# A change to a kernel

A Trainium2 kernel in raw Bass. Each change is traced through the code before it is run; then its result is given, and at the end why.

## The inputs

From the reference program:

~~~python
D_MODEL = 1024
BATCH = 1
SEQ = 1024
DEPTH = 1
DEC_BATCH = 1
DEC_SEQ = 32
PAST_LEN = 128
CHUNK = 64
PLE_DIM = 256
MIX_WIDTH = D_MODEL
CONV_CH = MIX_WIDTH // 2
POOL_CH = MIX_WIDTH - CONV_CH
CONV_K = 31
POOL_WINDOWS = (2, 4, 8, 16)
N_POOL_GROUPS = len(POOL_WINDOWS)
POOL_GROUP = POOL_CH // N_POOL_GROUPS
POOL_HIST = max(POOL_WINDOWS) - 1
IN_COLS = 2 * CONV_CH + POOL_CH
N_EXPERT_GROUPS = 4
EXPERTS_PER_GROUP = 8
N_EXPERTS = N_EXPERT_GROUPS * EXPERTS_PER_GROUP
TOP_K = 2
D_EXPERT = D_MODEL // 2
DISPATCH_BLOCK = 128
EPS = 1e-6
kernel_name = "hybrid_conv_pool_hmoe_stream_step"
~~~

The reference program's inputs, by name, type and shape:

~~~text
x_prompt: float32 [1, 1024, 1024]
x_sample: float32 [1, 32, 1024]
state_conv: float32 [1, 1, 30, 512]
state_pool: float32 [1, 1, 15, 512]
p_prompt: float32 [1, 1, 1024, 256]
p_sample: float32 [1, 1, 32, 256]
g_mix: float32 [1, 1024]
w_in: float32 [1, 1024, 1536]
w_dw: float32 [1, 31, 512]
b_dw: float32 [1, 512]
g_conv_ln: float32 [1, 512]
b_conv_ln: float32 [1, 512]
w_pw: float32 [1, 512, 512]
b_pw: float32 [1, 512]
w_pool: float32 [1, 4, 128, 128]
pool_scale: float32 [1, 512]
w_out: float32 [1, 1024, 1024]
g_ffn: float32 [1, 1024]
w_route_group: float32 [1, 1024, 4]
b_route_group: float32 [1, 4]
w_route_expert: float32 [1, 1024, 32]
b_route_expert: float32 [1, 32]
w_exp_gate: float32 [1, 32, 1024, 512]
w_exp_up: float32 [1, 32, 1024, 512]
w_exp_down: float32 [1, 32, 512, 1024]
g_ple: float32 [1, 1024]
w_ple_gate: float32 [1, 1024, 1024]
b_ple_gate: float32 [1, 1024]
w_ple_proj: float32 [1, 256, 1024]
g_final: float32 [1024]
~~~

## The kernel

This version passes the check below. Parts that the changes do not touch are left out, as marked.

~~~python
from contextlib import ExitStack
import concourse.bass as bass
from concourse import mybir
F32, F32R = mybir.dt.float32, mybir.dt.float32r
BF16, I32 = mybir.dt.bfloat16, mybir.dt.int32
ACT, ALU, AX = mybir.ActivationFunctionType, mybir.AluOpType, mybir.AxisListType
P = 128
D, SEQ, DEC, CH = 1024, 1024, 32, 512
PLE, TAPS, POOL_HIST, POOL_GROUPS = 256, 31, 15, 4
CONV_HIST = TAPS - 1
GROUPS, PER_GROUP, D_EXP = 4, 8, 512
EXPERTS = GROUPS * PER_GROUP
EPS = 1e-6
KD = D // P
KE = D_EXP // P
KC = CH // P
GAP = 32
SAMPLE = SEQ + GAP
TILES = (SAMPLE + DEC + P - 1) // P
ROWS = TILES * P
COLS = SAMPLE + DEC
CHUNKS = 3
CHUNK_AT = (0, 384, 640, COLS)
assert GAP >= CONV_HIST
P_BDW, P_GLN, P_BLN, P_BPW, P_SCALE = TAPS, TAPS + 1, TAPS + 2, TAPS + 3, TAPS + 4
# ... lines 26 to 32 stand in the diff
PIECE = 2048
SLOTS = 3
def matmul3(pe, out, x_hi, x_lo, w_hi, w_lo, start, stop):
# ... lines 36 to 38 left out
GU, DOWN = (0, 1, 2, 3), (4, 5)
PIECES = GU + DOWN
LANDED = (32, 32, 32, 32, 16, 16)
def load_piece(eng, S, s, n, slot, e):
    if type(n) is not int or n >= 1:
        eng.wait_ge(S.raw_loaded[s], n * LANDED[s])
    if type(n) is not int:
        eng.sem_inc(S.waits_met, 1)
    if type(n) is not int or n >= 2:
        eng.wait_ge(S.w_ready[s], n - 1)
    if type(n) is not int:
        eng.sem_inc(S.waits_met, 1)
    raw = S.raw[:, slot, s, :]
    if s in GU:
        rows = slice(2 * P * s, 2 * P * s + 2 * P)
# ... lines 54 to 56 left out
    else:
        first = 2 * P * (s - DOWN[0])
# ... lines 59 to 61 left out
def copy_piece(eng, S, n, s, items):
# ... lines 63 to 65 left out
    raw = S.raw[:, n % 2, s, :] if type(n) is int else S.raw[:, bass.ds(n % 2, 1), s, :]
    copy = eng.copy if s in (0, 2, 4) else eng.tensor_copy
    copy(S.work[s][:, :], raw).then_inc(S.w_ready[s], 1)
def gather_tokens(pool, S, i):
    pool.tensor_copy(S.ids[:, :], S.item_tokens[:, bass.ds(i, 1)]).then_inc(S.ids_ready, 1)
# ... lines 71 to 77 stand in the diff
PARTS = ("g", "a", "u")
PART_AT = {"a": 0, "g": CH, "u": 2 * CH}
KH = KD // 2
HALF = D // 2
# ... lines 82 to 90 left out
VEC_TAPS = TAPS - POOL_TAPS
def front(nc, S, i):
    A_PAD, U_PAD = CONV_HIST, POOL_HIST
    x_prompt, x_sample = i["x_prompt"], i["x_sample"]
    chunk = [slice(CHUNK_AT[n], CHUNK_AT[n + 1]) for n in range(CHUNKS)]
    width = [CHUNK_AT[n + 1] - CHUNK_AT[n] for n in range(CHUNKS)]
    part = [slice(ts[0] * P, min((ts[-1] + 1) * P, COLS)) for ts in GROUP_TILES]
# ... lines 98 to 100 left out
    with ExitStack() as ctx:
        sb = lambda n, s, d=F32, at=ctx: at.enter_context(nc.sbuf_tensor(n, s, d))
        sem = lambda n: S.stack.enter_context(nc.semaphore(n))
# ... lines 104 to 172 left out
        with nc.Block() as block:
            @block.sync
            def _(sp):
# ... lines 176 to 184 left out
                def load_w(c, s):
                    if c > 0:
                        sp.wait_ge(w_split[s], c)
                    at = PART_AT[s] + c * P
                    sp.dma_start(w_raw[s][:, :, :], S.w_in[:, :, at:at + P]).then_inc(w_loaded[s], 16)
# ... lines 190 to 197 left out
                for at, part in ((0, i["w_dw"][0]), (P_BDW, i["b_dw"]), (P_GLN, i["g_conv_ln"]), (P_BLN, i["b_conv_ln"]),
                                 (P_BPW, i["b_pw"]), (P_SCALE, i["pool_scale"]), (P_CHIST, i["state_conv"][0, 0]),
                                 (P_PHIST, i["state_pool"][0, 0])):
                    sp.dma_start(rows[at:at + part.shape[0], :], part).then_inc(par_loaded, 16)
                load_w(0, "u")
                for t in range(DEEP, TILES):
                    load_x(t)
                sp.wait_ge(turned, 2 * TILES)
                sp.dma_start(w_pw[:, :, :], i["w_pw"][0].rearrange("(k p) n -> p k n", p=P)).then_inc(S.mix_w_loaded, 16)
                sp.dma_start(w_pool[:, :, :], i["w_pool"][0].rearrange("g c d -> c g d")).then_inc(S.mix_w_loaded, 16)
                for c in range(1, KC):
                    for s in PARTS:
                        load_w(c, s)
# ... lines 211 to 218 stand in the diff
                sp.dma_start(gain2[:, :], i["g_ffn"][0].partition_broadcast(P)).then_inc(row_loaded, 16)
                sp.dma_start(S.route_bias[:, 0:GROUPS], i["b_route_group"][0].partition_broadcast(P)).then_inc(row_loaded, 16)
                sp.dma_start(S.route_bias[:, GROUPS:], i["b_route_expert"][0].partition_broadcast(P)).then_inc(row_loaded, 16)
                w_view = i["w_out"][0].rearrange("(k p) n -> p k n", p=P)
                for h in range(2):
                    sp.wait_ge(z_ready["a" if h == 0 else "u"], KC * CHUNKS if h == 1 else KC * CHUNKS)
                    for k in (0, KH):
                        sp.dma_start(wo_raw[h][:, k:k + KH, :], w_view[:, k:k + KH, half(h)]).then_inc(wo_loaded[h], 16)
                sp.wait_ge(side_left, 2)
                for at, n, out in ((0, CONV_HIST, S.conv_p), (CONV_HIST, CONV_HIST, S.conv_s),
                                   (2 * CONV_HIST, POOL_HIST, S.pool_p), (2 * CONV_HIST + POOL_HIST, POOL_HIST, S.pool_s)):
                    sp.dma_start(out[0, 0], state_rows[at:at + n, :]).then_inc(S.state_stored, 16)
                def load_x2(t):
# ... lines 232 to 234 left out
                    if t < TILES - 1:
# ... lines 236 to 241 left out
                def store_h(t):
                    sp.wait_ge(h2_ready, t + 1)
                    sp.dma_start(S.h2_rows[t * P:(t + 1) * P, :], h2[t % 2][:, :]).then_inc(h2_stored[t % 2], 16)
# ... lines 245 to 257 left out
                for j in range(3):
                    sp.wait_ge(x2_stored[j], 16 * ((TILES + 2 - j) // 3))
                for j in range(2):
                    sp.wait_ge(h2_stored[j], 16 * ((TILES + 1 - j) // 2))
            @block.gpsimd
            def _(pool):
                pool.memset(S.ident[:, :], 0.0).then_inc(const_set, 1)
                pool.wait_ge(const_set, 1)
                pool.affine_select(out=S.ident[:, :], in_=S.ident[:, :], compare_op=ALU.not_equal, fill=1.0,
                                   base=0, pattern=[[-1, P]], channel_multiplier=1).then_inc(const_set, 1)
# ... lines 268 to 277 left out
                for b, tiles in enumerate(BATCHES):
                    of = slice(tiles[0], tiles[-1] + 1)
                    pool.wait_ge(mean_ready, b + 1)
                    pool.tensor_tensor(rstd[:, of], ms[:, of], S.minus_half[:, 0:len(tiles)], ALU.pow).then_inc(rstd_ready, 1)
# ... lines 282 to 291 left out
                def add_taps(count):
                    for _ in range(count):
# ... lines 294 to 298 left out
                        of = lambda q: product[q % 2][:, 0:cols.stop - cols.start]
# ... lines 300 to 303 left out
                        elif j == 0:
# ... lines 305 to 307 left out
                            pool.tensor_tensor(out, of(0), of(1), ALU.add).then_inc(product_added, 1)
                        else:
                            pool.wait_ge(product_ready, v * POOL_TAPS + j + 2)
                            pool.wait_ge(product_added, v * (POOL_TAPS - 1) + j)
                            pool.tensor_tensor(out, out, of(j + 1), ALU.add).then_inc(product_added, 1)
# ... lines 313 to 334 left out
            def _(act):
# ... lines 336 to 353 left out
                def gates(c, n):
# ... lines 355 to 358 left out
                    act.activation(sig[n][:, 0:width[n]], g_bank[:, 0:width[n]], ACT.Sigmoid).then_inc(sig_ready, 1)
# ... lines 360 to 478 left out
                def w_out_hi(j):
                    h, k = j // 2, (j % 2) * KH
                    act.wait_ge(wo_loaded[h], 32)
                    act.activation(wo_hi[:, k:k + KH, half(h)], wo_raw[h][:, k:k + KH, :], ACT.Copy).then_inc(wo_hi_ready, 1)
# ... lines 483 to 492 left out
                def o_to_hi(m, first, last):
                    if m >= 2 and first == 0:
                        act.wait_ge(out_ready, 2 * (GROUP_TILES[m - 2][-1] + 1))
                    for n in range(first, last):
                        b, q = BLOCK_ORDER[n], m * BLOCKS + n
                        act.wait_ge(o_ready, q + 1)
                        of = o_hi[m % 2][:, (b + KC) % KD, 0:part_width[m]]
# ... lines 500 to 582 left out
            def _(dve):
                def mean(b):
                    tiles = BATCHES[b]
                    of = slice(tiles[0], tiles[-1] + 1)
                    dve.wait_ge(squared, tiles[-1] + 1)
                    dve.tensor_scalar(ms[:, of], ss[:, of], 1.0 / D, EPS, ALU.mult, ALU.add).then_inc(mean_ready, 1)
# ... lines 589 to 593 left out
                def take_lo(t):
                    n = rows_of[t]
                    for j in range(2):
                        q = 2 * t + j
                        dve.wait_ge(hi_ready, q + 1)
                        at = (slice(None), slice(j * KH, (j + 1) * KH), slice(t * P, t * P + n))
                        dve.tensor_tensor(h_lo[at], turn_bank[q % 3][:, :].rearrange("p (k n) -> p k n", n=P)[:, :, 0:n],
                                          h_hi[at].bitcast(F32), ALU.subtract).then_inc(lo_ready, 1)
# ... lines 602 to 605 left out
                def gated(c, n):
# ... lines 607 to 609 left out
                    dve.tensor_tensor(a_ext[c][:, A_PAD + CHUNK_AT[n]:A_PAD + CHUNK_AT[n + 1]], a_bank[n][:, 0:width[n]],
                                      sig[n][:, 0:width[n]], ALU.mult).then_inc(a_ready, 1)
# ... lines 612 to 615 left out
                def taps(count):
                    for _ in range(count):
# ... lines 618 to 621 left out
                        at = 0 if v < KC else 512
                        acc = taps_bank[:, at:at + cols.stop - cols.start]
                        src, w = a_ext[c][:, cols.start + k:cols.stop + k], S.par[:, c, k:k + 1]
                        base = v * (VEC_TAPS - 1)
# ... lines 626 to 633 left out
                        else:
                            dve.wait_ge(conv_step, base + k)
# ... lines 636 to 663 left out
                for g in range(POOL_GROUPS):
                    dve.tensor_scalar(inv[:, g, :], count[:, :], float(2 << g), None, ALU.min).then_inc(inv_step, 1)
# ... lines 666 to 668 left out
                for g in range(POOL_GROUPS):
                    dve.tensor_scalar(inv[:, g, :], inv[:, g, :], float(2 << g), None, ALU.mult).then_inc(inv_step, 1)
# ... lines 671 to 728 left out
                def w_out_lo(j):
                    h, k = j // 2, (j % 2) * KH
                    dve.wait_ge(wo_hi_ready, j + 1)
                    dve.tensor_tensor(wo_lo[:, k:k + KH, half(h)], wo_raw[h][:, k:k + KH, :],
                                      wo_hi[:, k:k + KH, half(h)].bitcast(F32), ALU.subtract).then_inc(wo_split, 1)
                def centre(m):
                    w = part_width[m]
                    dve.wait_ge(mean_sum, m + 1)
                    dve.tensor_tensor(conv[:, :, part[m]], conv[:, :, part[m]],
                                      ln_bank[:, 0:w].unsqueeze(1).to_broadcast([P, KC, w]), ALU.subtract).then_inc(centred, 1)
# ... lines 739 to 751 left out
                def scale(m):
                    w = part_width[m]
                    dve.wait_ge(bc_ready, m + 1)
                    dve.tensor_tensor(conv[:, :, part[m]], conv[:, :, part[m]],
                                      ln_bank[:, 0:w].unsqueeze(1).to_broadcast([P, KC, w]), ALU.mult).then_inc(scaled, 1)
# ... lines 757 to 772 left out
                def mean_square(t):
                    dve.wait_ge(squared2, t + 1)
                    dve.tensor_scalar(ms2[:, t:t + 1], ss2[:, t:t + 1], 1.0 / D, EPS, ALU.mult, ALU.add).then_inc(mean2, 1)
# ... lines 776 to 850 left out
            def _(pe):
                def turn(t):
                    n = rows_of[t]
                    pe.wait_ge(norm_ready, t + 1)
                    for j in range(2):
# ... lines 856 to 858 left out
                        for k in range(j * KH, (j + 1) * KH):
                            at = (k % KH) * P
# ... lines 861 to 884 left out
                for n in range(CHUNKS):
                    for t in range(3 * n, 3 * n + 3):
                        turn(t)
                    if n == CHUNKS - 1:
                        pe.wait_ge(par_loaded, 8 * 16)
                        pe.wait_ge(lo_ready, 2 * TILES - 2)
# ... lines 891 to 894 left out
                    pe.wait_ge(lo_ready, 2 * min(3 * n + 3, TILES))
# ... lines 896 to 946 left out
                def o_products(m):
                    w = part_width[m]
                    for n, b in enumerate(BLOCK_ORDER):
# ... lines 950 to 957 left out
                        else:
# ... lines 959 to 962 left out
                            at = (b - KC) * P
# ... lines 964 to 966 left out
                def out_products(t, h):
# ... lines 968 to 974 left out
                    for k in range(KD):
                        of = slice(j * P, j * P + n)
# ... lines 977 to 979 left out
                def turn2(t, j):
# ... lines 981 to 984 left out
                    for k in range(KH):
                        at = (j * KH + k) * P
# ... lines 987 to 1009 left out
                for m, ts in enumerate(GROUP_TILES[1:], 1):
# ... lines 1011 to 1028 left out
                    out_products(ts[1], 1)
                    turn2(ts[0], 1)
# ... lines 1031 to 1033 left out
                route(TILES - 2)
                turn2(TILES - 1, 0)
                turn2(TILES - 1, 1)
                route(TILES - 1)
def routing(nc, S, ple_proj, p_prompt, p_sample):
    T, E, G, C8 = TILES, EXPERTS, GROUPS, PER_GROUP
    with ExitStack() as ctx:
        sb = lambda n, s, d=F32: ctx.enter_context(nc.sbuf_tensor(n, s, d))
        sem = lambda n: S.stack.enter_context(nc.semaphore(n))
        bias = S.route_bias
        proj_out = [sb(f"projected{j}", [P, D]) for j in range(SLOTS)]
        p_rows, proj_w = sb("p_rows", [P, T, PLE]), sb("ple_proj", [P, PLE // P, D])
        lg = sb("logits", [P, T, G + E])
        idx = sb("iota_experts", [P, E])
# ... lines 1048 to 1054 stand in the diff
        ones_b = sb("ones_b", [P, P], BF16)
        best, gsel, gw = (sb(n, [P, T]) for n in ("best", "group", "group_weight"))
        g4, g4b = sb("group_work", [P, T, G]), sb("group_onehot", [P, T, G])
# ... lines 1058 to 1062 left out
        tot, base, rank = sb("tile_totals", [P, T, E]), sb("tile_base", [P, T + 1, E]), sb("rank", [P, T, E])
        t32 = sb("t32", [P, T, E])
        limit, further = sb("block_starts", [P, MAX_BLOCKS - 1]), sb("further_blocks", [P, E, MAX_BLOCKS - 1])
        tokens_low = sb("item_tokens_low", [P, ITEMS])
# ... lines 1067 to 1069 left out
        number, ended, owner, n1 = sb("item_numbers", [P, ITEMS + 1]), sb("ended", [P, E]), sb("owner", [P, 1]), sb("n1", [P, 1])
# ... lines 1071 to 1073 left out
        ps_items = ctx.enter_context(nc.psum_tensor("ps_items", [P, 2, ITEMS], F32))
# ... lines 1075 to 1084 left out
        chain, to_exp, to_rank, ranked = sem("route_chain"), sem("to_exp"), sem("to_rank"), sem("ranked")
        to_place, placed = sem("to_place"), sem("placed")
        bc = lambda ap, shape: ap.to_broadcast(shape)
        with nc.Block() as block:
            @block.sync
            def _(sp):
# ... lines 1091 to 1097 left out
                for s in PIECES:
                    load_piece(sp, S, s, 1, 1, slice(1, 2))
# ... lines 1100 to 1103 left out
                sp.wait_ge(S.y_cleared, 16 * (ITEMS * BLOCK // P - EXPERTS * BLOCK // P) + 16)
            @block.gpsimd
            def _(pool):
                pool.memset(p_rows[:, T - 1, :], 0.0).then_inc(p_cleared, 1)
                pool.iota(idx[:, :], pattern=[[1, E]], base=0, channel_multiplier=0, allow_small_or_imprecise_dtypes=True)
                pool.iota(number[:, :], pattern=[[1, ITEMS + 1]], base=0, channel_multiplier=0,
                          allow_small_or_imprecise_dtypes=True)
                pool.iota(lane[:, :], pattern=[[1, BLOCK]], base=0, channel_multiplier=0, allow_small_or_imprecise_dtypes=True)
                pool.iota(limit[:, :], pattern=[[BLOCK, MAX_BLOCKS - 1]], base=BLOCK, channel_multiplier=0,
                          allow_small_or_imprecise_dtypes=True)
                pool.iota(own_lane[:, :], pattern=[[0, 1]], base=0, channel_multiplier=1,
# ... lines 1115 to 1121 stand in the diff
                pool.iota(first_row[:, :, T - 1], pattern=[[0, 2]], base=0, channel_multiplier=1,
                          allow_small_or_imprecise_dtypes=True)
                pool.memset(ones_b[:, :], 1.0).then_inc(made, 1)
                pool.wait_ge(made, 1)
                pool.affine_select(out=valid[:, T - 1:T], in_=valid[:, T - 1:T], compare_op=ALU.is_ge, fill=0.0,
                                   base=-GAP, pattern=[[0, 1]], channel_multiplier=1).then_inc(made, 1)
# ... lines 1128 to 1135 stand in the diff
                gather_tokens(pool, S, 0)
            @block.scalar
            def _(act):
# ... lines 1139 to 1143 left out
                def leave_proj(t):
                    if t >= SLOTS:
                        act.wait_ge(proj_stored[t % SLOTS], t // SLOTS * 16)
                    for h in range(2):
                        half = slice(h * 512, (h + 1) * 512)
# ... lines 1149 to 1170 left out
            def _(pe):
# ... lines 1172 to 1181 left out
                def project(t):
                    pe.wait_ge(p_left, t + 1)
                    for h in range(2):
                        if t > 0:
                            pe.wait_ge(proj_left, 2 * t + h - 1)
                        for k in range(KP):
                            half = slice(h * 512, (h + 1) * 512)
# ... lines 1189 to 1200 left out
                pe.matmul(ps_rank[:, :, :], tri[:, :], ohs[:, :, :], start=True, stop=True).then_inc(ranked, 1)
                for t in range(2, 6):
                    turn_p(t + 1)
# ... lines 1204 to 1210 stand in the diff
                pe.wait_ge(to_place, 2)
                pe.matmul(ps_owner[:, 0:ITEMS + 1], owners[:, :], S.ident[:, 0:ITEMS + 1], start=True, stop=True).then_inc(placed, 1)
                for t in range(6, T):
# ... lines 1214 to 1217 left out
            def _(dve):
                links = [0]
                def step(ins):
                    links[0] += 1
                    ins.then_inc(chain, 1)
                    dve.wait_ge(chain, links[0])
                tt = lambda o, a, b, op: step(dve.tensor_tensor(o, a, b, op))
                ts = lambda o, a, s1, s2, o1, o2=None: step(
                    dve.tensor_scalar(o, a, s1, s2, o1) if o2 is None else dve.tensor_scalar(o, a, s1, s2, o1, o2))
                red = lambda o, a, op: step(dve.tensor_reduce(o, a, AX.X, op))
                def argfirst(out, values, best, n, work):
                    tt(work, values, bc(best.unsqueeze(2), [P, T, n]), ALU.is_equal)
                    step(dve.scalar_tensor_tensor(work, bc(idx[:, 0:n].unsqueeze(1), [P, T, n]), -float(E), work,
                                                  ALU.add, ALU.mult))
# ... lines 1232 to 1237 stand in the diff
                argfirst(gsel[:, :], lg[:, :, 0:G], best[:, :], G, g4[:, :, :])
                tt(g4[:, :, :], lg[:, :, 0:G], bc(best[:, :].unsqueeze(2), [P, T, G]), ALU.subtract)
                dve.sem_inc(to_exp, 1)
                tt(g4b[:, :, :], bc(idx[:, 0:G].unsqueeze(1), [P, T, G]), bc(gsel[:, :].unsqueeze(2), [P, T, G]), ALU.is_equal)
                tt(e32[:, :, :, :], lg[:, :, G:].rearrange("p t (g e) -> p t g e", g=G),
                   bc(g4b[:, :, :].unsqueeze(3), [P, T, G, C8]), ALU.mult)
# ... lines 1244 to 1246 left out
                red(m1[:, :], esel[:, :, :], ALU.max)
                argfirst(eid[:, 0, :], esel[:, :, :], m1[:, :], C8, e8[:, :, :])
                tt(e8[:, :, :], bc(idx[:, 0:C8].unsqueeze(1), [P, T, C8]), bc(eid[:, 0, :].unsqueeze(2), [P, T, C8]),
                   ALU.is_equal)
                step(dve.scalar_tensor_tensor(e8b[:, :, :], e8[:, :, :], -1e30, esel[:, :, :], ALU.mult, ALU.add))
                red(m2[:, :], e8b[:, :, :], ALU.max)
                argfirst(eid[:, 1, :], e8b[:, :, :], m2[:, :], C8, e8[:, :, :])
                tt(m2[:, :], m2[:, :], m1[:, :], ALU.subtract)
                dve.sem_inc(to_exp, 1)
                for k in range(2):
                    step(dve.scalar_tensor_tensor(eid[:, k, :], gsel[:, :], float(C8), eid[:, k, :], ALU.mult, ALU.add))
# ... lines 1258 to 1262 left out
                dve.sem_inc(to_rank, 1)
# ... lines 1264 to 1288 left out
                ranks = rk[:, :, :].rearrange("p k t -> p (k t)").unsqueeze(2)
                tt(further[:, 0:2 * T, :], bc(ranks, shape), bc(limit[:, :].unsqueeze(1), shape), ALU.is_ge)
                red(blk[:, :, :].rearrange("p k t -> p (k t)"), further[:, 0:2 * T, :], ALU.add)
                step(dve.scalar_tensor_tensor(in_item[:, :, :], blk[:, :, :], -float(BLOCK), rk[:, :, :], ALU.mult, ALU.add))
                tt(item[:, :, :], osk[:, :, :], blk[:, :, :], ALU.add)
                v2 = bc(valid[:, :].unsqueeze(1), [P, 2, T])
                step(dve.scalar_tensor_tensor(item[:, :, :], item[:, :, :], 1.0, v2, ALU.add, ALU.mult))
                ts(item[:, :, :], item[:, :, :], -1.0, None, ALU.add)
                flat = lambda ap: ap.rearrange("p k t -> p (k t)").unsqueeze(2)
                tt(at_row[:, :, :], bc(lane[:, :].unsqueeze(1), [P, 2 * T, BLOCK]), bc(flat(in_item[:, :, :]), [P, 2 * T, BLOCK]),
                   ALU.is_equal)
                tt(at_item[:, :, :], bc(number[:, 0:ITEMS].unsqueeze(1), [P, 2 * T, ITEMS]),
                   bc(flat(item[:, :, :]), [P, 2 * T, ITEMS]), ALU.is_equal)
                ts(token_parts[:, :, 0, :], at_item[:, :, :], own_lane[:, :], None, ALU.mult)
                tt(token_parts[:, :, 1, :], at_item[:, :, :], bc(flat(tile_of[:, :, :]), [P, 2 * T, ITEMS]), ALU.mult)
                dve.sem_inc(to_place, 1)
                ts(ended[:, :], incl[:, :], own_lane[:, :], None, ALU.is_le)
                red(owner[:, :], ended[:, :], ALU.add)
                step(dve.tensor_copy(owners[:, :], bc(owner[:, :], [P, P])))
                dve.sem_inc(to_place, 1)
# ... lines 1309 to 1316 stand in the diff
                for s in (GU[1], GU[3], DOWN[1]):
                    copy_piece(dve, S, 0, s, None)
                step(dve.scalar_tensor_tensor(s18[:, :, :], osk[:, :, :], float(BLOCK), rk[:, :, :], ALU.mult, ALU.add))
# ... lines 1320 to 1323 left out
                step(dve.tensor_copy(S.out_row[:, :, :], s18[:, :, :]))
                dve.wait_ge(placed, 2)
                step(dve.tensor_copy(S.item_expert[:, :], ps_owner[:, 0:ITEMS + 1]))
                dve.wait_ge(exp_ready, 2)
                red(gw[:, :], g4[:, :, :], ALU.add)
                step(dve.reciprocal(gw[:, :], gw[:, :]))
                ts(best[:, :], m2[:, :], 1.0, None, ALU.add)
                step(dve.reciprocal(best[:, :], best[:, :]))
                tt(S.gate[:, 0, :], best[:, :], gw[:, :], ALU.mult)
                tt(S.gate[:, 1, :], S.gate[:, 0, :], m2[:, :], ALU.mult)
def experts(nc, S, ple_gate, gains):
    with ExitStack() as ctx:
        sb = lambda n, s, d=F32: ctx.enter_context(nc.sbuf_tensor(n, s, d))
# ... lines 1337 to 1356 stand in the diff
                with sp.Fori(2, EXPERTS - 1, 2) as e:
                    for odd in range(2):
                        for s in PIECES:
                            load_piece(sp, S, s, e + odd, odd, bass.ds(e + odd, 1))
                for s in range(4):
                    sp.wait_ge(w_ready[s], EXPERTS - 1)
                    sp.wait_ge(S.raw_loaded[s], LANDED[s] * EXPERTS)
                    sp.dma_start(S.raw[:, 0, s, :].rearrange("p (k n) -> p k n", n=D), ple_gate[:, 2 * s:2 * s + 2, :])\
                      .then_inc(S.raw_loaded[s], 16)
                for s in DOWN:
                    sp.wait_ge(w_ready[s], EXPERTS - 1)
                for j in range(SLOTS):
                    sp.wait_ge(S.proj_stored[j], 16 * len(range(j, TILES, SLOTS)))
# ... lines 1370 to 1376 left out
            def _(pool):
                n_last = final_of(pool)
                def gather(i):
                    pool.wait_ge(S.x_gathered, i * 16)
                    pool.wait_ge(x_turned, i)
                    pool.sem_inc(S.waits_met, 1)
# ... lines 1383 to 1387 left out
            def _(act):
                end = final_of(act)
# ... lines 1390 to 1393 left out
                def leave_x(i):
                    act.wait_ge(x_turned, i + 1)
# ... lines 1396 to 1406 stand in the diff
                    if final:
                        for s in range(4):
# ... lines 1409 to 1414 left out
                    act.activation(act_g[:, :], ps_gu[:, 0, :], ACT.Silu).then_inc(silu_ready, 1)
                    if not final:
                        leave_x(i + 1)
                    if not first:
                        take(e, expert_of(act, i - 1), DOWN[0:1], i)
                        leave_y(i - 1)
# ... lines 1421 to 1434 stand in the diff
                end = final_of(dve)
                def take(now, before, slots, items):
# ... lines 1437 to 1439 left out
                def iteration(i, first=False, final=False):
# ... lines 1441 to 1445 left out
                    dve.tensor_tensor(hid[:, :], ps_gu[:, 1, :], act_g[:, :], ALU.mult).then_inc(hid_ready, 1)
                    if not final:
                        take(later, e, GU[3:4], i + 1)
                    if not first:
                        take(e, expert_of(dve, i - 1), DOWN[1:2], i)
                iteration(0, first=True)
                with dve.Fori(1, end) as i:
                    iteration(i)
                iteration(end, final=True)
                for j in range(SLOTS):
                    dve.wait_ge(S.proj_stored[j], 16 * len(range(j, TILES, SLOTS)))
                for s in range(4):
                    dve.wait_ge(S.ple_hi_ready, s + 1)
                    if s < len(DOWN):
                        dve.wait_ge(w_ready[DOWN[s]], EXPERTS)
                    dve.tensor_tensor(S.ple_lo[s][:, :], S.raw[:, 0, s, :], S.ple_hi[s][:, :].bitcast(F32), ALU.subtract)\
                       .then_inc(S.ple_split, 1)
            @block.tensor
            def _(pe):
# ... lines 1465 to 1471 stand in the diff
                    pe.wait_ge(xt_ready, i + 1)
                    if not first:
                        pe.wait_ge(hid_ready, i)
                    for s in GU:
# ... lines 1476 to 1499 stand in the diff
                gate_up(0, 0, first=True)
                turn_x(1)
                turn_hid(0)
                with pe.Fori(1, end) as i:
# ... lines 1504 to 1507 left out
                gate_up(end, EXPERTS - 1)
                down(end - 1, expert_of(pe, end - 1))
                turn_hid(end)
                down(end, EXPERTS - 1)
def embedding_gate(nc, S, y_prompt, y_sample):
    T, LAST = TILES, TILES - 1
    halves = [slice(0, 512), slice(512, D)]
    whole = [slice(0, D)]
# ... lines 1516 to 1521 left out
    with ExitStack() as ctx:
        sb = lambda n, s, d=F32: ctx.enter_context(nc.sbuf_tensor(n, s, d))
        sem = lambda n: S.stack.enter_context(nc.semaphore(n))
# ... lines 1525 to 1532 left out
        psum = lambda n, s: ctx.enter_context(nc.psum_tensor(n, s, F32))
        ps_g, ps_h = [psum(f"ps_gate{j}", [P, D]) for j in range(2)], [psum(f"ps_h3t{j}", [P, KD, P]) for j in range(2)]
        y1_in, y2_in, out_stored = ([sem(f"{n}{j}") for j in range(2)] for n in ("y1_gathered", "y2_gathered", "out_stored"))
        proj_loaded = S.proj_loaded
        x3_part, x3_ready, h3_ready, gates = (sem(n) for n in ("x3_part", "x3_ready", "h3_ready", "gates_ready"))
# ... lines 1538 to 1547 left out
        with nc.Block() as block:
# ... lines 1549 to 1575 left out
            def _(pool):
                def fetch(t):
# ... lines 1578 to 1581 left out
                    pool.sem_inc(S.waits_met, 1)
# ... lines 1583 to 1602 left out
            def _(act):
# ... lines 1604 to 1615 left out
                def to_hi(t):
                    for j, cols in enumerate(cols_in(t)):
                        ks = slice(cols.start // P, cols.stop // P)
                        act.wait_ge(turned, half_tiles + n_in(t, j))
                        if t >= 2:
                            act.wait_ge(gates, t - 1)
                        act.activation(h_hi[t % 2][:, ks, :], ps_h[t % 2][:, ks, :], ACT.Copy).then_inc(hi_ready, 1)
# ... lines 1623 to 1640 left out
            def _(dve):
# ... lines 1642 to 1665 left out
                def to_lo(t, j):
# ... lines 1667 to 1669 left out
                    if t >= 2:
                        dve.wait_ge(gates, t - 1)
                    dve.tensor_tensor(h_lo[t % 2][:, ks, :], ps_h[t % 2][:, ks, :], h_hi[t % 2][:, ks, :].bitcast(F32),
                                      ALU.subtract).then_inc(lo_ready, 1)
                def bias(t, j):
                    cols = cols_out(t)[j]
                    dve.wait_ge(gates, n_out(t, j))
# ... lines 1677 to 1719 left out
                dve.tensor_scalar(ss[:, 0, T:T + 1], ss[:, 1, LAST:T], 1.0 / D, EPS, ALU.mult, ALU.add).then_inc(mean_ready[1], 1)
# ... lines 1721 to 1729 left out
            def _(pe):
# ... lines 1731 to 1743 left out
                for t in range(LAST):
# ... lines 1745 to 1753 left out
                    for k in range(KH, KD):
                        for half in halves:
                            last = product(t, k, half)
                    last.then_inc(gates, 1)
                pe.wait_ge(biased, done_out(LAST - 2))
                pe.wait_ge(lo_ready, half_tiles + n_in(LAST))
                for half in halves:
                    for k in range(KD):
                        last = product(LAST, k, half)
                    last.then_inc(gates, 1)
def build(nc, i, o):
    S = Shared()
    S.x2_rows = nc.dram_tensor("x2_rows", [ROWS, D], F32).ap()
    S.h2_rows = nc.dram_tensor("h2_rows", [ROWS, D], F32).ap()
    S.proj_rows = nc.dram_tensor("proj_rows", [ROWS, D], F32).ap()
    S.y_rows = nc.dram_tensor("y_rows", [ITEMS * BLOCK, D], F32).ap()
    S.conv_p, S.pool_p, S.conv_s, S.pool_s = o["conv_p"], o["pool_p"], o["conv_s"], o["pool_s"]
    with ExitStack() as whole:
        S.stack = whole
# ... lines 1773 to 1781 stand in the diff
        S.routed = whole.enter_context(nc.semaphore("routed"))
        S.squared, S.mean_ready, S.rstd_ready = (
            [whole.enter_context(nc.semaphore(f"{n}{j}")) for j in range(2)] for n in ("squared", "mean_ready", "rstd_ready"))
        S.turned, S.hi_ready, S.lo_ready, S.sig_ready = (
            whole.enter_context(nc.semaphore(n)) for n in ("turned", "hi_ready", "lo_ready", "sig_ready"))
        S.proj_loaded = [whole.enter_context(nc.semaphore(f"proj_loaded{j}")) for j in range(2)]
        S.x2_loaded = [whole.enter_context(nc.semaphore(f"x2_loaded{j}")) for j in range(3)]
        S.raw_loaded, S.w_ready, S.w_used = (
            [whole.enter_context(nc.semaphore(f"{n}{s}")) for s in PIECES] for n in ("raw_loaded", "w_ready", "w_used"))
        S.ple_hi_ready, S.ple_split = (whole.enter_context(nc.semaphore(n)) for n in ("ple_hi_ready", "ple_split"))
        S.w_experts = (i["w_exp_gate"], i["w_exp_up"], i["w_exp_down"])
        S.par = sb("par", [P, KC, P_ALL])
        with ExitStack() as early:
            S.raw = sb("raw_weights", [P, 2, 6, PIECE], F32, early)
        region = sb("mixer", [P, 6 * PIECE])
        at = [0]
        def part(width, *shape):
            flat = region[:, at[0]:at[0] + width * shape[0]]
            at[0] += width * shape[0]
            return flat.rearrange("p (k n) -> p k n", n=width)
        S.conv, S.pooled = part(COLS, KC), part(COLS, KC)
        S.w_pw, S.w_pool = part(CH, KC), part(P, KC)
        S.state_rows = region[0:90, at[0]:at[0] + CH]
        S.diag = [region[:, at[0] + CH + j * P:at[0] + CH + (j + 1) * P] for j in range(2)]
        assert at[0] + CH + 2 * P <= 6 * PIECE
        S.state_stored, S.y_cleared = (whole.enter_context(nc.semaphore(n)) for n in ("state_stored", "y_cleared"))
        S.room = [region[:, j * D:(j + 1) * D] for j in range(12)]
        S.x2_in, S.proj_in = S.room[8:10], S.room[10:12]
        S.w_in = i["w_in"][0].rearrange("(k p) n -> p k n", p=P)
        with ExitStack() as routed:
            S.route_bank = routed.enter_context(nc.psum_tensor("ps_route", [P, 512], F32))
            S.ps_route = S.route_bank[:, 0:TILES * (GROUPS + EXPERTS)].rearrange("p (t n) -> p t n", n=GROUPS + EXPERTS)
            front(nc, S, i)
# ... lines 1815 to 1821 stand in the diff
            S.proj_stored = [whole.enter_context(nc.semaphore(f"proj_stored{j}")) for j in range(SLOTS)]
            routing(nc, S, blocks(i["w_ple_proj"]), i["p_prompt"], i["p_sample"])
        S.ple_lo += [sb(f"ple_lo{s}", [P, PIECE], F32R) for s in range(2, 4)]
        S.g_ple_rows, S.b_ple_rows, S.g_final_rows = (sb(n, [P, D]) for n in ("g_ple_rows", "b_ple_rows", "g_final_rows"))
        S.ple_rows_loaded = whole.enter_context(nc.semaphore("ple_rows_loaded"))
        experts(nc, S, blocks(i["w_ple_gate"]), (i["g_ple"][0], i["b_ple_gate"][0], i["g_final"]))
        embedding_gate(nc, S, o["y_prompt"], o["y_sample"])
_OUTS = {
    "y_prompt": (1, SEQ, D), "y_sample": (1, DEC, D), "conv_p": (1, 1, CONV_HIST, CH), "pool_p": (1, 1, POOL_HIST, CH),
    "conv_s": (1, 1, CONV_HIST, CH), "pool_s": (1, 1, POOL_HIST, CH),
}
def kernel(**inputs):
# ... lines 1834 to 1838 left out
    ins = {n: nc.dram_tensor(n, a.shape, mybir.dt.from_np(a.dtype), kind="ExternalInput").ap() for n, a in arrays.items()}
# ... lines 1840 to 1843 left out
~~~

## The check

Each version is built for the chip and then run in the instruction-level simulator with its race detector on. The run must end, and the outputs must be finite and agree with the reference within bounds. A version can fail by a data race, a semaphore race, a deadlock, NaN or inf, wrong values, a read of memory that it has not written, or a refusal by the build. The simulator fills memory that was never written with NaN and refuses most reads of bytes that still belong to an earlier tile. The race detector takes semaphore waits and drains, with what follows from them, as order. Queue order serves between TensorE's matmuls and transposes, except in the row-tile case below; on another engine it does not order a compute instruction's write after an earlier compute instruction's read, whatever the distance. It also counts as data races, when nothing orders them, two engines on one PSUM bank and 32-partition quadrant, reads included; two matmuls from different row tiles of one tiling mode into one bank and quadrant; and two Pool instructions in which different Q7 cores both read or both write the same 16 partitions, the cores being counted from each operand's start partition. A wait on an engine's compute instruction covers its earlier compute instructions. Most reads of SBUF or PSUM bytes last written under another tensor's name are refused, padding included.

## Change 1, to the kernel above

~~~diff
--- before.py
+++ after.py
@@ -26,7 +26,7 @@
 P_CHIST = TAPS + 5
 P_PHIST = P_CHIST + CONV_HIST
 P_ALL = P_PHIST + POOL_HIST
-BLOCK = 64
+BLOCK, SIDES = 64, P // 64
 MAX_BLOCKS = (SEQ + DEC + BLOCK - 1) // BLOCK
 MAX_EXTRA = 2 * (SEQ + DEC) // BLOCK
 ITEMS = EXPERTS + MAX_EXTRA
@@ -71,7 +71,7 @@
     pool.wait_ge(S.ids_ready, i + 1)
     pool.sem_inc(S.waits_met, 1)
     pool.indirect_dma_start(out=S.x_tokens[:, :], out_offset=None,
-                            in_=S.h2_rows.rearrange("t (h n) -> (t h) n", h=2),
+                            in_=S.h2_rows.rearrange("t (h n) -> (t h) n", h=SIDES),
                             in_offset=bass.IndirectOffsetOnAxis(ap=S.ids[:, :], axis=0)).then_inc(S.x_gathered, 16)
 class Shared:
     pass
@@ -211,8 +211,9 @@
                 with sp.Fori(EXPERTS * BLOCK // P, ITEMS * BLOCK // P) as e:
                     sp.dma_start(S.y_rows[bass.ds(e * P, P), :].rearrange("p (j n) -> p j n", n=P),
                                  S.zero[:, :].unsqueeze(1).to_broadcast([P, KD, P])).then_inc(S.y_cleared, 16)
-                sp.dma_start(S.y_rows[(ITEMS - 1) * BLOCK:ITEMS * BLOCK, :].rearrange("p (j n) -> p j n", n=P),
-                             S.zero[0:BLOCK, :].unsqueeze(1).to_broadcast([BLOCK, KD, P])).then_inc(S.y_cleared, 16)
+                rest = ITEMS * BLOCK % P
+                sp.dma_start(S.y_rows[ITEMS * BLOCK - rest:ITEMS * BLOCK, :].rearrange("p (j n) -> p j n", n=P),
+                             S.zero[0:rest, :].unsqueeze(1).to_broadcast([rest, KD, P])).then_inc(S.y_cleared, 16)
                 sp.dma_start(w_route[:, :, 0:GROUPS], i["w_route_group"][0].rearrange("(k p) n -> p k n", p=P)).then_inc(row_loaded, 16)
                 sp.dma_start(w_route[:, :, GROUPS:], i["w_route_expert"][0].rearrange("(k p) n -> p k n", p=P)).then_inc(row_loaded, 16)
                 sp.wait_ge(norm_ready, TILES)
@@ -1048,7 +1049,7 @@
         valid = sb("valid_rows", [P, T])
         first_row = sb("first_rows", [P, 2, T])
         lane, tile_of = sb("iota_lanes", [P, BLOCK]), sb("tile_numbers", [P, 2, T])
-        own_lane, own_half = sb("own_lane", [P, 1]), sb("own_half", [P, 1])
+        own_lane, own_side, past = sb("own_lane", [P, 1]), sb("own_side", [P, 1]), sb("past_sides", [P, SIDES - 1])
         at_row = sb("at_row", [P, 2 * T, BLOCK], BF16)
         at_item, token_parts = sb("at_item", [P, 2 * T, ITEMS], BF16), sb("token_parts", [P, 2 * T, 2, ITEMS], BF16)
         tri = sb("earlier", [P, P], BF16)
@@ -1115,7 +1116,6 @@
                           allow_small_or_imprecise_dtypes=True)
                 pool.iota(tile_of[:, :, :], pattern=[[0, 2], [1, T]], base=0, channel_multiplier=0,
                           allow_small_or_imprecise_dtypes=True)
-                pool.memset(own_half[:, :], 1.0)
                 pool.memset(valid[:, :], 1.0)
                 pool.memset(tri[:, :], 1.0)
                 pool.memset(first_row[:, :, 0:T - 1], 0.0)
@@ -1128,8 +1128,6 @@
                 pool.wait_ge(made, 2)
                 pool.affine_select(out=valid[:, T - 1:T], in_=valid[:, T - 1:T], compare_op=ALU.is_ge, fill=0.0,
                                    base=GAP + DEC - 1, pattern=[[0, 1]], channel_multiplier=-1)
-                pool.affine_select(out=own_half[:, :], in_=own_half[:, :], compare_op=ALU.is_ge, fill=0.0,
-                                   base=-BLOCK, pattern=[[0, 1]], channel_multiplier=1)
                 pool.affine_select(out=tri[:, :], in_=tri[:, :], compare_op=ALU.is_gt, fill=0.0,
                                    base=0, pattern=[[1, P]], channel_multiplier=-1).then_inc(made, 1)
                 pool.wait_ge(S.tokens_ready, 1)
@@ -1204,7 +1202,7 @@
                     project(t)
                 pe.wait_ge(to_place, 1)
                 for a in range(2 * T):
-                    for h in range(2):
+                    for h in range(SIDES):
                         last = pe.matmul(ps_items[h * BLOCK:(h + 1) * BLOCK, :, :], at_row[:, a, :], token_parts[:, a, :, :],
                                          start=(a == 0), stop=(a == 2 * T - 1))
                 last.then_inc(placed, 1)
@@ -1232,6 +1230,8 @@
                     red(out, work, ALU.min)
                     ts(out, out, float(E), None, ALU.add)
                 dve.wait_ge(made, 3)
+                ts(past[:, :], limit[:, 0:SIDES - 1], own_lane[:, :], None, ALU.is_le)
+                red(own_side[:, :], past[:, :], ALU.add)
                 dve.wait_ge(S.routed, T)
                 tt(lg[:, :, :], S.ps_route[:, :, :], bc(bias[:, :].unsqueeze(1), [P, T, G + E]), ALU.add)
                 red(best[:, :], lg[:, :, 0:G], ALU.max)
@@ -1309,8 +1309,8 @@
                 ts(n1[:, :], incl[:, E - 1:E], -1.0, None, ALU.add)
                 step(dve.tensor_copy(S.last_item[:, :], n1[:, :]))
                 dve.wait_ge(placed, 1)
-                ts(tokens_low[:, :], ps_items[:, 0, :], 2.0, own_half[:, :], ALU.mult, ALU.add)
-                step(dve.scalar_tensor_tensor(tokens_low[:, :], ps_items[:, 1, :], float(2 * P), tokens_low[:, :],
+                ts(tokens_low[:, :], ps_items[:, 0, :], float(SIDES), own_side[:, :], ALU.mult, ALU.add)
+                step(dve.scalar_tensor_tensor(tokens_low[:, :], ps_items[:, 1, :], float(SIDES * P), tokens_low[:, :],
                                               ALU.mult, ALU.add))
                 step(dve.tensor_copy(S.item_tokens[:, :], tokens_low[:, :]))
                 dve.sem_inc(S.tokens_ready, 1)
@@ -1337,20 +1337,21 @@
         sem = lambda n: S.stack.enter_context(nc.semaphore(n))
         work, w_ready, w_used = S.work, S.w_ready, S.w_used
         x = S.x_tokens
-        x_t = sb("x_turned", [P, KH, P])
-        act_g, hid = sb("act_gate", [P, D_EXP // 2]), sb("hidden", [P, D_EXP // 2])
-        h_t = sb("h_turned", [P, KE // 2, P])
-        y = sb("y_tile", [P, HALF])
+        x_t = sb("x_turned", [P, KD // SIDES, P])
+        act_g, hid = sb("act_gate", [P, D_EXP // SIDES]), sb("hidden", [P, D_EXP // SIDES])
+        h_t = sb("h_turned", [P, KE // SIDES, P])
+        y = sb("y_tile", [P, D // SIDES])
         psum = lambda n, s: ctx.enter_context(nc.psum_tensor(n, s, F32))
-        ps_x, ps_gu = psum("ps_x", [P, KH, P]), psum("ps_gate_up", [P, 2, D_EXP // 2])
-        ps_h, ps_y = psum("ps_h", [P, KE // 2, P]), psum("ps_y", [P, HALF])
+        ps_x, ps_gu = psum("ps_x", [P, KD // SIDES, P]), psum("ps_gate_up", [P, 2, D_EXP // SIDES])
+        ps_h, ps_y = psum("ps_h", [P, KE // SIDES, P]), psum("ps_y", [P, D // SIDES])
         x_gathered = S.x_gathered
         x_turned, xt_ready = sem("x_turned"), sem("xt_ready")
         silu_ready, hid_ready, hid_turned, ht_ready = (sem(n) for n in ("silu_ready", "hid_ready", "hid_turned", "ht_ready"))
         y_left, y_stored = sem("y_left"), sem("y_stored")
         final_of = lambda eng: eng.value_load(S.last_item[0:1, 0:1], min_val=EXPERTS - 1, max_val=ITEMS - 1)
         expert_of = lambda eng, i: eng.value_load(S.item_expert[0:1, bass.ds(i, 1)], min_val=0, max_val=EXPERTS - 1)
-        side = [slice(j * BLOCK, (j + 1) * BLOCK) for j in range(2)]
+        side = [slice(j * BLOCK, (j + 1) * BLOCK) for j in range(SIDES)]
+        share = lambda width, j: slice(j * width // SIDES, (j + 1) * width // SIDES)
         with nc.Block() as block:
             @block.sync
             def _(sp):
@@ -1396,11 +1397,11 @@
                     act.activation(x_t[:, :, :], ps_x[:, :, :], ACT.Copy).then_inc(xt_ready, 1)
                 def leave_y(i):
                     act.wait_ge(w_used[DOWN[1]], i + 1)
-                    act.wait_ge(y_stored, i * 32 + 32)
+                    act.wait_ge(y_stored, i * 16 * SIDES + 16 * SIDES)
                     act.activation(y[:, :], ps_y[:, :], ACT.Copy).then_inc(y_left, 1)
                     act.wait_ge(y_left, i + 2)
-                    for h in range(2):
-                        act.dma_start(S.y_rows[bass.ds(i * BLOCK, BLOCK), h * HALF:(h + 1) * HALF], y[side[h], :])\
+                    for j in range(SIDES):
+                        act.dma_start(S.y_rows[bass.ds(i * BLOCK, BLOCK), share(D, j)], y[side[j], :])\
                            .then_inc(y_stored, 16)
                 def iteration(i, first=False, final=False):
                     e = 0 if first else expert_of(act, i)
@@ -1421,14 +1422,14 @@
                     act.wait_ge(hid_turned, i + 1)
                     act.activation(h_t[:, :, :], ps_h[:, :, :], ACT.Copy).then_inc(ht_ready, 1)
                 act.sem_inc(y_left, 1)
-                act.sem_inc(y_stored, 32)
+                act.sem_inc(y_stored, 16 * SIDES)
                 leave_x(0)
                 iteration(0, first=True)
                 with act.Fori(1, end) as i:
                     iteration(i)
                 iteration(end, final=True)
                 leave_y(end)
-                act.wait_ge(y_stored, end * 32 + 64)
+                act.wait_ge(y_stored, end * 16 * SIDES + 32 * SIDES)
                 act.sem_inc(S.waits_met, 1)
             @block.vector
             def _(dve):
@@ -1465,7 +1466,7 @@
                 end = final_of(pe)
                 def turn_x(i):
                     pe.wait_ge(x_gathered, i * 16 + 16)
-                    for k in range(KH):
+                    for k in range(KD // SIDES):
                         last = pe.transpose(ps_x[:, k, :], x[:, k * P:(k + 1) * P], S.ident[:, :])
                     last.then_inc(x_turned, 1)
                 def gate_up(i, e, first=False):
@@ -1476,24 +1477,26 @@
                         pe.wait_ge(w_ready[s], e + 1)
                         for k in (2 * s, 2 * s + 1):
                             w = work[s].rearrange("p (k m n) -> p k m n", k=2, m=2)[:, k % 2, :, :]
-                            for j in range(2):
-                                last = pe.matmul(ps_gu[side[j], :, :], x_t[:, k % KH, side[k // KH]],
-                                                 w[:, :, j * 256:(j + 1) * 256], start=(k == 0), stop=(k == KD - 1))
+                            of, c = divmod(k, KD // SIDES)
+                            for j in range(SIDES):
+                                last = pe.matmul(ps_gu[side[j], :, :], x_t[:, c, side[of]], w[:, :, share(D_EXP, j)],
+                                                 start=(k == 0), stop=(k == KD - 1))
                         last.then_inc(w_used[s], 1)
                 def down(i, e):
                     pe.wait_ge(ht_ready, i + 1)
                     pe.wait_ge(y_left, i + 1)
                     for s in DOWN:
                         pe.wait_ge(w_ready[s], e + 1)
-                        for k in range(2):
-                            for j in range(2):
-                                at = k * D + j * HALF
-                                last = pe.matmul(ps_y[side[j], :], h_t[:, k, side[s - DOWN[0]]], work[s][:, at:at + HALF],
-                                                 start=(s == DOWN[0] and k == 0), stop=(s == DOWN[1] and k == 1))
+                        for k in range(2 * (s - DOWN[0]), 2 * (s - DOWN[0]) + 2):
+                            w = work[s].rearrange("p (k n) -> p k n", k=2)[:, k % 2, :]
+                            of, c = divmod(k, KE // SIDES)
+                            for j in range(SIDES):
+                                last = pe.matmul(ps_y[side[j], :], h_t[:, c, side[of]], w[:, share(D, j)],
+                                                 start=(k == 0), stop=(k == KE - 1))
                         last.then_inc(w_used[s], 1)
                 def turn_hid(i):
                     pe.wait_ge(hid_ready, i + 1)
-                    for k in range(KE // 2):
+                    for k in range(KE // SIDES):
                         last = pe.transpose(ps_h[:, k, :], hid[:, k * P:(k + 1) * P], S.ident[:, :])
                     last.then_inc(hid_turned, 1)
                 turn_x(0)
@@ -1773,9 +1776,6 @@
         sb = lambda n, s, d=F32, at=whole: at.enter_context(nc.sbuf_tensor(n, s, d))
         S.ident, S.ones, S.minus_half = sb("ident", [P, P]), sb("ones", [P, P]), sb("minus_half", [P, 4])
         S.zero = sb("zero_rows", [P, P])
-        S.gate, S.out_row = sb("gates", [P, 2, TILES]), sb("out_rows", [P, 2, TILES], I32)
-        S.last_item, S.item_expert = sb("last_item", [P, 1], I32), sb("item_expert", [P, ITEMS + 1], I32)
-        S.item_tokens = sb("item_tokens", [P, ITEMS], I32)
         S.route_bias = sb("route_bias", [P, GROUPS + EXPERTS])
         S.mix_w_loaded = whole.enter_context(nc.semaphore("mix_w_loaded"))
         S.waits_met = whole.enter_context(nc.semaphore("waits_met"))
@@ -1815,7 +1815,10 @@
             S.ple_hi = [sb(f"ple_hi{s}", [P, PIECE], F32R) for s in range(4)]
             S.ple_lo = [sb(f"ple_lo{s}", [P, PIECE], F32R) for s in range(2)]
             S.work = [sb(f"weights{s}", [P, PIECE]) for s in PIECES]
-            S.ids, S.x_tokens = sb("token_ids", [P, 1], I32), sb("x_tokens", [P, HALF])
+            S.gate, S.out_row = sb("gates", [P, 2, TILES]), sb("out_rows", [P, 2, TILES], I32)
+            S.last_item, S.item_expert = sb("last_item", [P, 1], I32), sb("item_expert", [P, ITEMS + 1], I32)
+            S.item_tokens = sb("item_tokens", [P, ITEMS], I32)
+            S.ids, S.x_tokens = sb("token_ids", [P, 1], I32), sb("x_tokens", [P, D // SIDES])
             S.ids_ready, S.tokens_ready, S.x_gathered = (
                 whole.enter_context(nc.semaphore(n)) for n in ("ids_ready", "tokens_ready", "x_gathered"))
             blocks = lambda w: w[0].rearrange("(k p) n -> p k n", p=P)
~~~

### Trace

1. The diff, hunk by hunk.
 - `SIDES = P // 64` is added.
 - The gather view uses `h=SIDES`.
 - The tail clear of `S.y_rows` uses `rest`.
 - `own_half` becomes `own_side`, and `past` is new.
 - Pool loses one memset and one affine_select on `own_half`.
 - The item-placement loop on `ps_items` runs over `SIDES`.
 - DVE gains two steps after `made`, 3.
 - `tokens_low` takes its constants from `SIDES`.
 - In experts, the buffer shapes, `side`, `share`, the `y_stored` counts, `turn_x`, `gate_up`, `down` and `turn_hid` are restated.
 - Five small SBUF tensors move from before `front` to after it.

2. Constants. P = 128 gives SIDES = 2. MAX_EXTRA = 2112 // 64 = 33, ITEMS = 65 and MAX_BLOCKS = 1119 // 64 = 17. `rest` = 4160 % 128 = 64, so the last clear covers rows 4096 to 4159, the same as `(ITEMS - 1) * BLOCK`. The Fori runs from 2048 // 128 = 16 to 4160 // 128 = 32, covering rows 2048 to 4095. Neither a gap nor an overlap appears. The `y_cleared` total expected by routing is 16 * (32 - 16) + 16, one increment of 16 for each of 17 DMAs, and that number of DMAs is unchanged.

3. Does `own_side` hold what `own_half` held? The old value was 1 kept where p - 64 >= 0, else 0. Now `ts(past[:, :], limit[:, 0:SIDES - 1], own_lane[:, :], None, ALU.is_le)` compares limit[0] = base = BLOCK = 64 with p. The operand order is in0 op scalar, as in `ended`, so 64 <= p gives 1 for p >= 64. `red(own_side, past, ALU.add)` sums one column. The values are equal. Shapes are [P,1] from `limit[:, 0:1]`, output [P,1], and the reduction goes over a free axis of length 1. All operands are fp32 in SBUF, and VectorE may read a [P,1] scalar per partition.

4. Are `limit` and `own_lane` written before DVE reads them? Both are Pool iotas issued before `pool.memset(ones_b...)`. DVE stands behind `dve.wait_ge(made, 3)`, which the `tri` select satisfies last, and a wait on an engine's compute instruction covers its earlier compute instructions. The read closes.
 RAW from `past` to `own_side` goes through `step`, which increments `chain` and waits for `links[0]`. The Trainium skill's VectorE page warns that a same-engine read after write needs a semaphore, and this wait is that semaphore. The later read of `own_side` in `tokens_low` is behind the second step's wait.

5. The removed Pool instructions carried no `then_inc`. `made` still receives 1 (ones_b), 2 (the first `valid` select) and 3 (`tri`). `pool.wait_ge(made, 1)` and `pool.wait_ge(made, 2)` still stand, so the in-place selects on `valid` and `tri` keep their order after the memsets. No wait goes with the removed code.
 The two new steps raise `chain` by 2 in total, and `links` is a Python counter that raises every later DVE wait by the same 2. The printed `dve.sem_inc` handoffs use `to_exp`, `to_rank`, `to_place` and `tokens_ready`, which are separate. Whether a left-out line waits on `chain` by constant cannot be seen. Nothing printed does.

6. Placement and tokens. The loop gives h = 0 to output partitions 0:64 and h = 1 to 64:128, with 130 columns each (2 * 65), as before. `tokens_low` = 2 * ps[0] + side, then + 256 * ps[1]. `float(SIDES)` = 2.0 and `float(SIDES * P)` = 256.0. The gather view has 2 * ROWS rows of 512 columns, and `x_tokens` is [P, 512], which matches.

7. Experts shapes: KD // SIDES = 4 = KH, D_EXP // 2 = 256, KE // 2 = 2 and D // 2 = 512. `ps_x` is 2 KiB, `ps_gu` 2 KiB, `ps_h` 1 KiB and `ps_y` 2 KiB, all unchanged, each within one bank.

8. `gate_up`, first k: s = 0, k = 0 gives divmod(0, 4) = (0, 0), the moving operand is `w[:, :, 0:256]` for j = 0 and 256:512 for j = 1, start true. Middle: s = 2, k = 4 gives (1, 0), hence `side[1]`, where the old form gave k % 4 = 0 and k // 4 = 1. Last: k = 7 gives (1, 3), stop true. Each output is [64, 2, 256] with a moving shape [P, 2, 256]. The j sides occupy partitions 0:64 and 64:128, different quadrants, so each start clears its own zero region only.

9. `down`: s = 4 runs k = 0, 1 and s = 5 runs k = 2, 3. divmod(k, 2) yields (0,0), (0,1), (1,0), (1,1), equal to the old `side[s - DOWN[0]]` and k. The weight slice is block k % 2, columns j * 512 to (j + 1) * 512, which equals the old `at = k * D + j * HALF`. Start falls at k = 0 only, stop at k = 3. One increment of `w_used[s]` per s remains.

10. Could `y_stored` drift? It is seeded with `16 * SIDES` = 32. leave_y(0) waits for 32, then two DMAs add 32, giving 64. leave_y(1) waits for 1 * 32 + 32 = 64. leave_y(end) leaves end * 32 + 64, and the final wait is end * 32 + 64. The wait precedes overwriting `y`, and the target is the full total, so no partial DMA count can pass. `i * 16 * SIDES` is a left-to-right product of a loop value by integers. Fine.

11. The moved tensors. `sb` defaults to `at=whole`, so they live until the end. They are now allocated after `S.work`. `raw` is 96 KiB, and its space is retaken by `mixer` (48 KiB), then `ple_hi` (32 KiB) and `ple_lo` (16 KiB), totalling 96 KiB exactly. Would the move put them inside `raw`'s range? No: they come after those, and after `S.work`, so expert loads into `raw` do not reach them. Inserting them ahead of `ple_hi` would have broken that, but the diff places them behind.

12. Who writes those bytes before the first read? They may reuse bytes of a front buffer. `last_item`, `item_expert` (66 columns), `item_tokens` (65 columns) and `out_row` are written whole by routing's tensor_copies, and `S.gate` by two multiplies covering both k. Readers come later: `gather_tokens(pool, S, 0)` follows `pool.wait_ge(S.tokens_ready, 1)`, and the value_loads are in the next block. No printed front line names any of the five; one that did would fail at build, and none shows.
 Front stores to x2 and h2 are waited on before its block ends; the state stores read `mixer`, not this space.

13. Space. The routing-phase tensors are the same set in a different order, plus one tiny `past`. Front has less beneath it. Growth is at most a padded column, so no total is formed.

14. Weighing. Everything reduces to the old numbers at SIDES = 2. The riskiest new access is the early DVE read of `limit` and `own_lane`, closed by `dve.wait_ge(made, 3)`; next is the relocation, closed by its position after `S.work` and the full writes in routing. The forecast is that the version passes.

Verdict before the run: it passes the check (chance of passing: 93 in 100).

### Result

The version passed the check. It also gave the right result on a Trainium2 chip.

## Why change 1 passed

A near version failed with a data race:

~~~text
RaceCondition: Single-core race (core 0)
WRITE(last_item) without proper synchronization with prior op WRITE(raw_weights) that updates raw_loaded0 to 48, but this WRITE only waited on raw_loaded0 >= 32. The prior op is SDMA packets on HWDGE queue of SP (qSPDynamicHW) engines 0,1,2,3,4,5,6,7,8,9,10,11,12,13,14,15 (#102 on engine 0).
Prior Instruction I-3788 :  SP DMACopy wait:S[raw_loaded0]>=32 out=[dt.float32@raw_weights_set+12288:[[24576, 128], [1024, 2], [1, 512]]] in=[dt.float32@w_exp_gate_set+524288:[[512, 128], [65536, 2], [1, 512]]] queue=qSPDynamicHW mode=Copy oob_is_err=True cce_op=AluOpType.bypass single_packet=False ant_dge_precooked=True  update:S[raw_loaded0]+=16
[cut]
~~~

From that version to this one:

~~~diff
--- before.py
+++ after.py
@@ -1813,10 +1813,10 @@
             S.ps_route = S.route_bank[:, 0:TILES * (GROUPS + EXPERTS)].rearrange("p (t n) -> p t n", n=GROUPS + EXPERTS)
             front(nc, S, i)
+            S.ple_hi = [sb(f"ple_hi{s}", [P, PIECE], F32R) for s in range(4)]
+            S.ple_lo = [sb(f"ple_lo{s}", [P, PIECE], F32R) for s in range(2)]
+            S.work = [sb(f"weights{s}", [P, PIECE]) for s in PIECES]
             S.gate, S.out_row = sb("gates", [P, 2, TILES]), sb("out_rows", [P, 2, TILES], I32)
             S.last_item, S.item_expert = sb("last_item", [P, 1], I32), sb("item_expert", [P, ITEMS + 1], I32)
             S.item_tokens = sb("item_tokens", [P, ITEMS], I32)
-            S.ple_hi = [sb(f"ple_hi{s}", [P, PIECE], F32R) for s in range(4)]
-            S.ple_lo = [sb(f"ple_lo{s}", [P, PIECE], F32R) for s in range(2)]
-            S.work = [sb(f"weights{s}", [P, PIECE]) for s in PIECES]
             S.ids, S.x_tokens = sb("token_ids", [P, 1], I32), sb("x_tokens", [P, D // SIDES])
             S.ids_ready, S.tokens_ready, S.x_gathered = (
~~~

The move of `S.last_item` and its companions could most easily have broken. `S.raw` belongs to `early`, and later tensors reuse its 98,304 bytes per partition (2 x 6 x 2048 fp32). `mixer` takes 49,152 of them, which is slot 0. `S.ple_hi` (32,768) and `S.ple_lo` (16,384) take the other 49,152, which is slot 1. Because `S.ple_hi` and `S.ple_lo` precede the small tensors, they lie past `raw`.

The near version created `S.gate` through `S.item_tokens` directly after `front`, ahead of `S.ple_hi`, so they began at slot 1. Its message names the prior write at `raw_weights_set+12288`, and 12288 elements is where slot 1 starts. That DMA comes from `load_piece(sp, S, s, 1, 1, slice(1, 2))` with s = 0, which waits for `raw_loaded0` >= 32 and raises it to 48. The write of `last_item` knew only of 32, so nothing ordered it after that load.

The deciding rule comes from the code and the message: a tensor laid over `raw` must not be written while loads into its bytes are in flight. The Trainium skill's DMA page adds that only the full increment shows that data has landed. The passing order gives slot 1 to `S.ple_hi` and `S.ple_lo[0:2]`. The printed write of `S.ple_lo` stands in `experts`; the write of `S.ple_hi` is in left-out lines, and `experts` waits for it on `S.ple_hi_ready`.

The trace in hindsight. The forecast was right. Step 11 decided it: it added 48, 32 and 16 KiB to exactly `raw`'s 96 KiB and foresaw that placing the small tensors ahead of `ple_hi` would break, which the near version's race then showed. Step 5 left a doubt about an unseen wait on `chain` by constant, and step 12 one about the front buffers beneath the moved tensors. Both rested on left-out lines, and the simulator pass settles both for this version. Step 13 formed no space total; the successful build settles that the tensors fit.

To carry over. When tensor allocations are moved or reordered beside a released buffer that DMAs still fill, add up in bytes which tensors fall on each of its slots. Check that every tensor laid there is written only after the loads into its bytes are waited on, or that those loads wait for its last use.
